# A change to a kernel

A Trainium2 kernel in raw Bass. Each change is traced through the code before it is run; then its result is given, and at the end why.

## The inputs

From the reference program:

~~~python
D_MODEL = 1024
BATCH = 1
SEQ = 256
DEPTH = 2
N_Q_HEADS = 16
N_KV_HEADS = 4
HEAD_DIM = D_MODEL // N_Q_HEADS
Q_PER_KV = N_Q_HEADS // N_KV_HEADS
WINDOW = 128
ATTN_BLOCK = 128
QKV_WIDTH = (N_Q_HEADS + 2 * N_KV_HEADS) * HEAD_DIM
N_BUCKETS = 32
MAX_DISTANCE = 128
SSM_EXPAND = 2
D_INNER = SSM_EXPAND * D_MODEL
SSM_HEAD_DIM = 64
N_SSM_HEADS = D_INNER // SSM_HEAD_DIM
N_SSM_GROUPS = 4
SSM_HEADS_PER_GROUP = N_SSM_HEADS // N_SSM_GROUPS
D_STATE = 128
CONV_WIDTH = 4
SSM_CHUNK = 128
D_XBC = D_INNER + 2 * N_SSM_GROUPS * D_STATE
D_IN_PROJ = D_INNER + D_XBC + N_SSM_HEADS
D_FF = 7 * D_MODEL // 2
N_EXPERTS = 8
TOP_K = 2
N_ATTN_LAYERS = (DEPTH + 1) // 2
N_SSM_LAYERS = DEPTH // 2
NORM_EPS = 1e-6
kernel_name = 'swa_sink_ssd_moe_hybrid'
_drawn_inputs = setup_inputs
def setup_inputs(seed: int = 0) -> dict:
    key = jax.random.key(seed)
    ks = jax.random.split(key, 24)
    f32 = jnp.float32
    nrm = lambda k, shape, sc: jax.random.normal(k, shape, f32) * sc
    na, nm = N_ATTN_LAYERS, N_SSM_LAYERS
    dt0 = jnp.exp(jax.random.uniform(ks[13], (nm, N_SSM_HEADS), f32)
                  * (math.log(0.1) - math.log(0.001)) + math.log(0.001))
    dt0 = jnp.maximum(dt0, 1e-4)
    return {
        'x': nrm(ks[0], (BATCH, SEQ, D_MODEL), 1.0),
        'c': nrm(ks[1], (BATCH, D_MODEL), 1.0),
        'ada_w': nrm(ks[2], (DEPTH, D_MODEL, 6 * D_MODEL), D_MODEL ** -0.5),
        'ada_b': nrm(ks[3], (DEPTH, 6 * D_MODEL), 0.02),
        'norm_gain': 1.0 + nrm(ks[4], (DEPTH, 2, D_MODEL), 0.1),
        'rel_bias': nrm(ks[5], (N_BUCKETS, N_Q_HEADS), 0.5),
        'attn_w_qkv': nrm(ks[6], (na, D_MODEL, QKV_WIDTH), D_MODEL ** -0.5),
        'attn_q_gain': 1.0 + nrm(ks[7], (na, HEAD_DIM), 0.1),
        'attn_k_gain': 1.0 + nrm(ks[8], (na, HEAD_DIM), 0.1),
        'attn_sinks': nrm(ks[9], (na, N_Q_HEADS), 0.5),
        'attn_w_o': nrm(ks[10], (na, N_Q_HEADS * HEAD_DIM, D_MODEL), (N_Q_HEADS * HEAD_DIM) ** -0.5),
        'ssm_w_in': nrm(ks[11], (nm, D_MODEL, D_IN_PROJ), D_MODEL ** -0.5),
        'ssm_conv_w': nrm(ks[12], (nm, CONV_WIDTH, D_XBC), CONV_WIDTH ** -0.5),
        'ssm_conv_b': nrm(ks[14], (nm, D_XBC), 0.02),
        'ssm_dt_bias': dt0 + jnp.log(-jnp.expm1(-dt0)),
        'ssm_a_log': jnp.log(jax.random.uniform(ks[15], (nm, N_SSM_HEADS), f32, 1.0, 16.0)),
        'ssm_d': 1.0 + nrm(ks[16], (nm, N_SSM_HEADS), 0.1),
        'ssm_norm_w': 1.0 + nrm(ks[17], (nm, D_INNER), 0.1),
        'ssm_w_out': nrm(ks[18], (nm, D_INNER, D_MODEL), D_INNER ** -0.5),
        'ffn_w_gu': nrm(ks[19], (na, D_MODEL, 2 * D_FF), D_MODEL ** -0.5),
        'ffn_w_down': nrm(ks[20], (na, D_FF, D_MODEL), D_FF ** -0.5),
        'moe_w_router': nrm(ks[21], (nm, D_MODEL, N_EXPERTS), D_MODEL ** -0.5),
        'moe_w_gu': nrm(ks[22], (nm, N_EXPERTS, D_MODEL, 2 * D_FF), D_MODEL ** -0.5),
        'moe_w_down': nrm(ks[23], (nm, N_EXPERTS, D_FF, D_MODEL), D_FF ** -0.5),
    }
def setup_inputs(seed=0):
    import zlib
    import numpy as np
    out = dict(_drawn_inputs(seed))
    spreads = {}
    factors = {'ssm_conv_b': 3.14, 'attn_sinks': 2.727}
    for name, (base, spread) in spreads.items():
        noise = np.random.default_rng([zlib.crc32(name.encode()), seed]).standard_normal(out[name].shape)
        drawn = base * np.exp(spread * noise) if base else spread * noise
        out[name] = jnp.asarray(drawn.astype(out[name].dtype))
    for name, factor in factors.items():
        out[name] = (out[name] * factor).astype(out[name].dtype)
    return out
~~~

## The kernel

This version passes the check below. Parts that the changes do not touch are left out, as marked.

~~~python
import math
import numpy as np
import concourse.bass as bass
from concourse import mybir
P = 128
D = 1024
SEQ = 256
T = SEQ // P
KD = D // P
HEADS, KV, HD = 16, 4, 64
GQ = HEADS // KV
QKV = (HEADS + 2 * KV) * HD
# ... lines 13 to 24 left out
HALF = 512
# ... lines 26 to 32 left out
EARLY = {"qkv": 3, "wo": 4, "ffn": 2, "proj": 3, "wout": 4}
# ... lines 34 to 38 left out
    if dist < exact:
        return dist
    return min(BUCKETS - 1, exact + int(math.log(dist / exact) / math.log(MAXDIST / exact) * (BUCKETS - exact)))
def shape_constants():
    i = np.arange(P)
    square = np.zeros((P, 6, P), np.float32)
    square[:, 5] = np.eye(P)[::-1]
    square[:, 0] = np.eye(P)
    square[:, 1] = 1
    square[:, 2] = i[:, None] <= i[None]
    square[:, 3] = i[:, None] < i[None]
    square[:, 4] = i[None]
    table = np.zeros((BUCKETS + 1, 3 * P), np.float32)
    for j in range(3 * P):
        dist = 2 * P - 1 - j
        table[bucket_of(dist) if 0 <= dist < WINDOW else BUCKETS, j] = 1
    return square.reshape(P, 6 * P), table
def build(nc, A, out, square_in, table_in, overflow_at=P, debug=None):
    f32, f32r, i32, u32 = mybir.dt.float32, mybir.dt.float32r, mybir.dt.int32, mybir.dt.uint32
    ACT = mybir.ActivationFunctionType
    ALU = mybir.AluOpType
    AX = mybir.AxisListType
    top = [(nc.sbuf_base + 31) // 32 * 32]
    def place(name, shape, dtype=f32, at=None):
        size = int(np.prod(shape[1:])) * 4
        if at is None:
            at = top[0]
            top[0] += (size + 31) // 32 * 32
        return nc.alloc_sbuf_tensor_at(name, shape, dtype, offset=at)
    def area(size):
        top[0] += size
        return top[0] - size
    raw = place("raw", [P, RAW, TW])
    w_hi = place("w_hi", [P, SPLIT, TW], f32r)
    w_lo = place("w_lo", [P, SPLIT, TW], f32r)
    x = place("x", [P, T, D])
    A_AT = area(2 * KD * SEQ * 4)
    U_AT = area(2 * FK * SEQ * 4)
    mod = place("mod", [P, 7, D])
    S_AT = area(2 * D * 4)
    square = place("square", [P, 5, P])
    F_AT = area(4096)
    bias_rows = place("bias_rows", [12, D])
    vecs = place("vecs", [P, P])
    cond = place("cond", [P, KD])
    cond_hi, cond_lo = (place(n, [P, KD], f32r) for n in ("cond_hi", "cond_lo"))
    ss, ms, rs = (place(n, [P, 2]) for n in ("ss", "ms", "rs"))
    flag = place("flag", [1, 1], i32)
    spare = place("spare", [P, 9])
    w_r = place("w_r", [P, KD, EXPERTS])
    comb = place("comb", [P, T, EXPERTS + 1])
    slot_of = place("slot_of", [P, T, EXPERTS + 1])
    assert top[0] <= nc.sbuf_usable_end, top[0]
    ident, ones, tri, tri_strict, column = (square[:, n, :] for n in range(5))
    rel_rows = place("rel_rows", [BUCKETS, HEADS], f32, A_AT + 512)
    vec_rows = place("vec_rows", [P, P], f32, A_AT)
    a_hi = place("a_hi", [P, KD, SEQ], f32r, A_AT)
    a_lo = place("a_lo", [P, KD, SEQ], f32r, A_AT + KD * SEQ * 4)
    ada = place("ada", [P, 2, D], f32, S_AT)
    hm = place("hm", [P, T, D], f32, S_AT)
    h_hi = place("h_hi", [P, FK, SEQ], f32r, U_AT)
    h_lo = place("h_lo", [P, FK, SEQ], f32r, U_AT + FK * SEQ * 4)
# ... lines 101 to 108 stand in the diff
    sc = place("sc", [P, 2, GQ * 2 * P], f32, U_AT + 40960)
    qk_square = place("qk_square", [P, T, HEADS * HD], f32, U_AT + 40960)
    p_t = [place("p_t0", [P, 1, GQ * P], f32, U_AT + 53248), place("p_t1", [P, 2, GQ * P], f32, U_AT + 49152)]
    k2 = place("k2", [P, T, KV, 2, HD], f32, U_AT + 53248)
    sinks = place("sinks", [P, HEADS], f32, F_AT)
    qk_gain = place("qk_gain", [P, 2, HD], f32, F_AT + 64)
    relb = place("relb", [BUCKETS + 1, HEADS], f32, F_AT + 576)
    table = place("table", [BUCKETS + 1, 3 * P], f32, F_AT + 640)
    reltab = place("reltab", [HEADS, 3 * P], f32, F_AT + 2176)
    NQK = HEADS + KV
    qk_ss = place("qk_ss", [P, T, NQK], f32, F_AT + 3712)
    stat = place("stat", [P, 2, 4, GQ], f32, F_AT + 3872)
    z_s = place("z_s", [P, T, DI], f32, U_AT)
    xbc = place("xbc", [P, T, XBC], f32, U_AT + 16384)
    b_t = place("b_t", [P, SG, SEQ], f32, U_AT + 40960)
    c_t = place("c_t", [P, SG, SEQ], f32, U_AT + 45056)
    u_pad = place("u_pad", [P, 2, 2, SEQ + TAPS], f32, S_AT)
    cv = place("cv", [P, 2, 2, SEQ], f32, U_AT + 49152)
    dec = place("dec", [P, 2, HG * P], f32, U_AT + 49152)
    xd = place("xd", [P, 2, HG * SHD], f32, A_AT)
    xde = place("xde", [P, 2, HG * SHD], f32, A_AT + 4096)
    y_tmp = place("y_tmp", [P, HG * SHD], f32, S_AT)
    y_sq = place("y_sq", [P, HG * SHD], f32, S_AT + 2048)
    state = place("state", [P, SG, HG * SHD], f32, A_AT + 8192)
    w_dt = place("w_dt", [P, KD, SH], f32, F_AT)
    w_dt_hi = place("w_dt_hi", [P, KD, SH], f32r, S_AT + 4160)
    w_dt_lo = place("w_dt_lo", [P, KD, SH], f32r, S_AT + 5184)
    srow = place("srow", [P, 3, SH], f32, F_AT + 1024)
    dt = place("dt", [P, T, SH], f32, F_AT + 1408)
    dt_a = place("dt_a", [P, T, SH], f32, F_AT + 1664)
    dt_e = place("dt_e", [P, T, SH], f32, F_AT + 1920)
    acs = place("acs", [P, 2 * T, SH], f32, F_AT + 2176)
    acs_e = place("acs_e", [P, T, SH], f32, F_AT + 2688)
    end_e = place("end_e", [P, T, SH], f32, F_AT + 2944)
    cbm = place("cbm", [P, P], f32, F_AT + 3200)
    yss = place("yss", [P, T, SG], f32, F_AT + 3712)
    y_hi = place("y_hi", [P, DI // P, SEQ], f32r, A_AT)
    y_lo = place("y_lo", [P, DI // P, SEQ], f32r, U_AT)
    EH = FK * P * 4
    e_hi = place("e_hi", [P, FK, P], f32r, U_AT)
    e_lo = place("e_lo", [P, FK, P], f32r, U_AT + EH)
    t_hi = place("t_hi", [P, T, D], f32r, U_AT + 2 * EH)
    t_lo = place("t_lo", [P, T, D], f32r, U_AT + 2 * EH + 8192)
    y_sum = place("y_sum", [P, T, D], f32, U_AT + 2 * EH + 16384)
    pick = place("pick", [P, T, P], f32r, U_AT + 2 * EH + 24576)
    put = place("put", [P, T, P], f32r, U_AT + 2 * EH + 25600)
    g_hi = place("g_hi", [P, KD, P], f32r, A_AT)
    g_lo = place("g_lo", [P, KD, P], f32r, A_AT + 4096)
    yd_hi = place("yd_hi", [P, D], f32r, A_AT + 8192)
    yd_lo = place("yd_lo", [P, D], f32r, A_AT + 12288)
    w_r_hi = place("w_r_hi", [P, KD, EXPERTS], f32r, F_AT + 2816)
    w_r_lo = place("w_r_lo", [P, KD, EXPERTS], f32r, F_AT + 3072)
    lg = place("lg", [P, T, EXPERTS], f32, F_AT + 2304)
    mx = place("mx", [P, T, 8], f32, F_AT + 2368)
    mi = place("mi", [P, T, 8], u32, F_AT + 2432)
    mif = place("mif", [P, T, 8], f32, F_AT + 2496)
    oh = place("oh", [P, T, 2, EXPERTS], f32, F_AT + 2560)
    tw = place("tw", [P, T, 3], f32, F_AT + 2688)
    msk = place("msk", [P, T, EXPERTS], f32, F_AT + 2720)
    cmax = place("cmax", [P, 1], f32, F_AT + 2784)
    acc = [nc.alloc_psum_tensor(f"acc{n}", [P, 2 * HALF], f32) for n in range(3)]
    xb = [nc.alloc_psum_tensor(f"xb{n}", [P, HALF], f32) for n in range(2)]
    rel_dram = nc.dram_tensor("rel_scratch", (HEADS, 3 * P), f32, kind="Internal").ap()
    def r32(ap):
        return ap.bitcast(f32)
    sem = nc.alloc_semaphore
    raw_ready = [sem(f"raw_ready{n}") for n in range(RAW)]
    raw_used = sem("raw_used")
    hi_ready = sem("hi_ready")
    w_used = sem("w_used")
    acc_full = sem("acc_full")
    acc_done = [sem(f"acc_done{n}") for n in range(3)]
    xb_full = sem("xb_full")
    xb_done = [sem(f"xb_done{n}") for n in range(2)]
    xb_hi = sem("xb_hi")
    dve_step = sem("dve_step")
    act_step = sem("act_step")
    ld_square, ld_rows, ld_vecs, ld_x, ld_tab, ld_att, ld_bias, ld_mix, ld_norm, ld_router, st_rel, st_out = (
        sem(n) for n in ("ld_square", "ld_rows", "ld_vecs", "ld_x", "ld_tab", "ld_att", "ld_bias", "ld_mix",
                         "ld_norm", "ld_router", "st_rel", "st_out"))
    relb_set, cond_ready, ada_ready, ld_gain = (
        sem(n) for n in ("relb_set", "cond_ready", "ada_ready", "ld_gain"))
    ss_ready, ms_ready, root_ready, hm_ready, x_ready = (
        sem(n) for n in ("ss_ready", "ms_ready", "root_ready", "hm_ready", "x_ready"))
    qk_sq, qk_ms, qk_root, qk_ready, max_ready, exp_ready, p_ready = (
        sem(n) for n in ("qk_sq", "qk_ms", "qk_root", "qk_ready", "max_ready",
                         "exp_ready", "p_ready"))
    small_hi, small_lo = sem("small_hi"), sem("small_lo")
    gate_ready = sem("gate_ready")
    z_ready, u_ready, cv_ready, cs_ready, norm_free = (
        sem(n) for n in ("z_ready", "u_ready", "cv_ready", "cs_ready", "norm_free"))
    dtv_ready, dte_ready, dta_ready, acs_ready, acse_ready = (
        sem(n) for n in ("dtv_ready", "dte_ready", "dta_ready", "acs_ready", "acse_ready"))
    d_ready, e_ready, mt_ready, y_ready, yss_ready, yms_ready, yroot, yn_ready = (
        sem(n) for n in ("d_ready", "e_ready", "mt_ready", "y_ready", "yss_ready", "yms_ready",
                         "yroot", "yn_ready"))
    t_hi_ready, t_lo_ready, tw_in, tw_exp, mask_ready, route_ready = (
        sem(n) for n in ("t_hi_ready", "t_lo_ready", "tw_in", "tw_exp", "mask_ready", "route_ready"))
    pick_ready, put_ready, yd_hi_ready, yd_lo_ready, final_step = (
        sem(n) for n in ("pick_ready", "put_ready", "yd_hi_ready", "yd_lo_ready", "final_step"))
    def ada_before(s):
        return min(n_ada, s * n_ada // (BODY - KD))
    def ada_after(s):
        return ada_before(s + 1) != ada_before(s)
    n_ada = 6 * KD
    raw0, spl0, pc0, pr0 = {}, {}, {}, {}
    at = [0, 0, 0, 0]
    for stage, raws, splits, pieces, pairs in (
        ("start", 0, 0, 2, 0), ("ada", 2 * KD, 2 * KD, 0, 2), ("norm0", 0, 0, 4, 0),
        ("qkv", 12, 12, 0, 4), ("heads", 0, 0, 6 + 2, 0), ("attend", 4 * KD, 0, 20 + 6, 12),
        ("wo", KD, KD, 0, 2), ("norm1", 0, 0, 4, 0),
        ("ffn", BODY + n_ada, BODY, 2 * FJ + 12, 2 * FJ + 2), ("norm2", 0, 0, 4, 0),
        ("proj", 5 * KD, 5 * KD, 1 + 22 + 1, 10),
        ("ssd", 0, 0, 8, 16), ("ynorm", 0, 0, 8, 0), ("wout", 2 * KD, 2 * KD, 0, 2),
        ("norm3", 0, 0, 4, 0), ("route", 0, 0, 2, 0), ("moe", 0, 0, 0, 0),
    ):
        raw0[stage], spl0[stage], pc0[stage], pr0[stage] = at
        at = [a + b for a, b in zip(at, (raws, splits, pieces, pairs))]
    def body_pieces(mixture):
        after = {}
        for j in range(FJ):
            after.setdefault(KD * (j + 1) + 3, []).extend(("h", j, t) for t in range(1 if mixture else T))
        if mixture:
            for n in range(2 * T):
                after.setdefault(2 * KD + 4 + 2 * n, []).append(("scatter", n // 2, n % 2))
            after.setdefault(3 * KD + 4, []).append(("put",))
            for n in range(4):
                after.setdefault(FJ * KD + 8 + 4 * n, []).append(("gather", n // 2, n % 2))
        else:
            done = 0
            for s in range(BODY):
                if ada_after(s):
                    done += 1
                    if done % KD == 0:
                        c = done // KD - 1
                        after.setdefault(min(s + 1, BODY - 1), []).extend(("ada", c, n) for n in range(2))
        order, n = {}, 0
        for s in sorted(after):
            order[s] = [(n + m, *what) for m, what in enumerate(after[s])]
            n += len(after[s])
        return order
    PIECES = {False: body_pieces(False), True: body_pieces(True)}
    assert sum(len(v) for v in PIECES[True].values()) == 16
    assert sum(len(v) for v in PIECES[False].values()) == 2 * FJ + 12
    def pieces_read_after(mixture, s):
        last = s == BODY - 1
        found = list(PIECES[mixture].get(s - LEAD, []))
        if last:
            for later in range(s - LEAD + 1, BODY):
                found += PIECES[mixture].get(later, [])
        return found
    UNITS = [(g, b) for g in range(KV) for b in range(T)]
# ... lines 261 to 265 left out
    att_piece, out_piece, bias_piece, n = {}, {}, {0: pc0["heads"] + 6}, pc0["attend"]
    for u, (g, b) in enumerate(UNITS):
# ... lines 268 to 272 left out
        if u < KV - 1:
# ... lines 274 to 276 left out
    assert n + 1 == pc0["wo"]
    def turn_piece(t, part):
        return pc0["heads"] + (2 * T + t if part == 2 else 2 * t + part)
# ... lines 280 to 295 left out
    sums_piece = pc0["proj"] + 2
    cv_piece, n = {("f", 0): pc0["proj"] + 1}, pc0["proj"] + 3
# ... lines 298 to 300 left out
    assert n == pc0["ssd"]
# ... lines 302 to 304 left out
    class Body:
        def __init__(self, mixture, e=0, rnd=0):
            self.mixture, self.e = mixture, e
            self.tiles = 1 if mixture else T
            if mixture:
                self.raw = raw0["moe"] + rnd * EXPERTS * BODY
                self.spl = spl0["moe"] + rnd * EXPERTS * BODY
                self.pc = pc0["moe"] + rnd * ROUND_PIECES + 4
                self.pr = pr0["moe"] + rnd * EXPERTS * (FJ + 1)
                self.rnd = rnd
            else:
                self.raw, self.spl, self.pc, self.pr, self.rnd = raw0["ffn"], spl0["ffn"], pc0["ffn"], pr0["ffn"], 0
        def raw_no(self, s):
            extra = 0 if self.mixture else ada_before(s)
            return self.raw + s + extra
        def pair(self, j, t):
            if not self.mixture:
                n = self.pr + T * j + t
                return n % 3, n // 3
            q = 2 if j == FJ else j % 2
            used = pair_uses0[q] + self.rnd * EXPERTS * moe_uses[q] + (0 if j == FJ else j // 2)
            return q, used + self.e * moe_uses[q]
        def full(self, j):
            return self.spl + KD * (j + 1) + self.e * BODY
    def rep(e, per):
        return e * per
    def swiglu_source(w_gu, w_down, s):
        if s < FJ * KD:
            j, k = divmod(s, KD)
            return w_gu[k * P:(k + 1) * P, :].rearrange("p (h n) -> p h n", h=2)[:, :, j * HALF:(j + 1) * HALF]
        k = s - FJ * KD
        return w_down[k * P:(k + 1) * P, :]
    block = nc.Block()
    with block:
        @block.sync
        def _(sp):
            def load(no, src, e=0):
                if no >= RAW:
                    sp.wait_ge(raw_used, no - RAW + 1 + rep(e, BODY))
                dst = raw[:, no % RAW, :]
                if len(src.shape) == 3:
                    dst = dst.rearrange("p (h n) -> p h n", h=src.shape[1])
                sp.dma_start(dst, src).then_inc(raw_ready[no % RAW], 16)
            def row(src, n):
                return bass.AP(src.tensor, src.offset, [[0, P], [1, n]])
            sp.dma_start(square[:, :, :], square_in[:, 0:5 * P].rearrange("p (n m) -> p n m", n=5)).then_inc(ld_square, 16)
            sp.dma_start(reversal, square_in[:, 5 * P:6 * P]).then_inc(ld_square, 16)
            sp.dma_start(vec_rows[0:KD, :], A["c"].rearrange("b (k p) -> (b k) p", p=P)).then_inc(ld_vecs, 16)
            sp.dma_start(vec_rows[KD:KD + TAPS * CH, :], A["ssm_conv_w"][0].rearrange("t (k p) -> (t k) p", p=P)).then_inc(ld_vecs, 16)
            sp.dma_start(vec_rows[KD + TAPS * CH:P, :], A["ssm_conv_b"].rearrange("b (k p) -> (b k) p", p=P)).then_inc(ld_vecs, 16)
            sp.dma_start(table[:, :], table_in).then_inc(ld_tab, 16)
            sp.dma_start(rel_rows[:, :], A["rel_bias"]).then_inc(ld_tab, 16)
            sp.dma_start(bias_rows[:, :], A["ada_b"].rearrange("l (g n) -> (l g) n", n=D)).then_inc(ld_rows, 16)
            sp.dma_start(x[:, :, :], A["x"][0].rearrange("(t p) n -> p t n", p=P)).then_inc(ld_x, 16)
            sp.dma_start(w_r[:, :, :], A["moe_w_router"][0].rearrange("(k p) n -> p k n", p=P)).then_inc(ld_router, 16)
            sp.dma_start(sinks[:, :], row(A["attn_sinks"], HEADS)).then_inc(ld_att, 16)
            sp.dma_start(qk_gain[:, 0, :], row(A["attn_q_gain"], HD)).then_inc(ld_att, 16)
            sp.dma_start(qk_gain[:, 1, :], row(A["attn_k_gain"], HD)).then_inc(ld_att, 16)
            def ada_load(layer, no, i):
                c, k = divmod(i, KD)
                load(no, A["ada_w"][layer, k * P:(k + 1) * P, c * D:(c + 1) * D])
            no = 0
            for i in range(2 * KD):
                ada_load(0, no, i)
                no += 1
                if i == KD:
                    for half in range(2):
                        sp.dma_start(mod[:, 1 + 3 * half, :], row(A["norm_gain"][0, half:half + 1, :], D)).then_inc(ld_gain, 16)
                    sp.wait_ge(xb_done[1], 1)
                    sp.dma_start(rel_dram, reltab[:, :]).then_inc(st_rel, 16)
            w = A["attn_w_qkv"][0]
            for k in range(KD):
                load(no, w[k * P:(k + 1) * P, 0:D])
                no += 1
# ... lines 379 to 391 stand in the diff
                load(no, A["attn_w_o"][0, k * P:(k + 1) * P, :])
                no += 1
            if debug == "x0":
                sp.wait_ge(x_ready, T)
                sp.dma_start(out[0].rearrange("(t p) n -> p t n", p=P), x[:, :, :]).then_inc(st_out, 16)
                sp.wait_ge(st_out, 16)
                return
            n = 0
            for s in range(BODY):
                load(no, swiglu_source(A["ffn_w_gu"][0], A["ffn_w_down"][0], s))
                no += 1
                if s == RAW:
                    sp.wait_ge(hm_ready, 4 * T)
                    for c in range(6):
                        src = A["norm_gain"][1, c // 3:c // 3 + 1, :] if IS_SCALE[c] else A["ada_b"][1:2, c * D:(c + 1) * D]
                        sp.dma_start(mod[:, MOD_SLOT[1][c], :], row(src, D)).then_inc(ld_gain, 16)
                if ada_after(s):
                    ada_load(1, no, n)
                    n += 1
                    no += 1
            if debug == "x1":
                sp.wait_ge(x_ready, 2 * T)
                sp.dma_start(out[0].rearrange("(t p) n -> p t n", p=P), x[:, :, :]).then_inc(st_out, 16)
                sp.wait_ge(st_out, 16)
                return
            w = A["ssm_w_in"][0]
            for i in range(5 * KD):
                g, k = PROJ_GROUPS[i // KD], i % KD
                load(no, w[k * P:(k + 1) * P, g * TW:(g + 1) * TW])
                no += 1
                if i == KD - 1:
                    sp.wait_ge(x_ready, 2 * T)
                    sp.dma_start(w_dt[:, :, :], w[:, 5 * TW:NPROJ].rearrange("(k p) n -> p k n", p=P)).then_inc(ld_mix, 16)
                    for r, name in enumerate(("ssm_dt_bias", "ssm_a_log", "ssm_d")):
                        sp.dma_start(srow[:, r, :], row(A[name], SH)).then_inc(ld_mix, 16)
            sp.wait_ge(norm_free, 1)
            sp.dma_start(mod[:, 0:2, :], bass.AP(A["ssm_norm_w"].tensor, 0, [[0, P], [1, DI]])).then_inc(ld_norm, 16)
            for k in range(2 * KD):
                load(no, A["ssm_w_out"][0, k * P:(k + 1) * P, :])
                no += 1
            if debug == "x2":
                sp.wait_ge(x_ready, 3 * T)
                sp.dma_start(out[0].rearrange("(t p) n -> p t n", p=P), x[:, :, :]).then_inc(st_out, 16)
                sp.wait_ge(st_out, 16)
                return
            assert no == raw0["moe"]
            def experts(rnd):
                with sp.Fori(0, EXPERTS) as e:
                    for s in range(BODY):
                        load(raw0["moe"] + rnd * EXPERTS * BODY + s,
                             swiglu_source(A["moe_w_gu"][0, e], A["moe_w_down"][0, e], s), e)
            experts(0)
            sp.wait_ge(route_ready, 1)
            most = sp.value_load(flag[0:1, 0:1], min_val=0, max_val=SEQ)
            with sp.If(most > overflow_at):
                experts(1)
            sp.wait_ge(x_ready, 3 * T + 1)
            sp.dma_start(out[0].rearrange("(t p) n -> p t n", p=P), x[:, :, :]).then_inc(st_out, 16)
            sp.wait_ge(st_out, 16)
        @block.scalar
        def _(act):
            steps = [0]
            def own(ins):
# ... lines 455 to 469 left out
            def piece(c):
                act.wait_ge(xb_full, c + 1)
                return xb[c % 2]
            def gemm(stage, evacuate, groups, after=None):
# ... lines 474 to 479 left out
                for gi, n_tiles in enumerate(groups):
# ... lines 481 to 490 left out
            def norm_root(n):
                warm(ACT.Sqrt)
                if n == 0:
                    act.wait_ge(ld_x, 16)
# ... lines 495 to 500 left out
            def norm(n, stage):
                if n:
                    norm_root(n)
                for hf in range(2):
                    for t in range(T):
                        b = piece(pc0[stage] + T * hf + t)
# ... lines 507 to 524 left out
            early_hi("qkv")
            norm(0, "norm0")
            def qkv_out(g, pr):
                lo, n = (0, D) if g == 0 else (D, QKV - D)
                for t in range(T):
                    act.activation(qkv[:, t, lo:lo + n], acc[(pr + t) % 3][:, 0:n], ACT.Copy).then_inc(acc_done[(pr + t) % 3], 1)
            QK_PARTS = ((slice(0, HEADS), slice(0, D)), (slice(HEADS, NQK), slice(D, NQK * HD)))
            def qk_squares(part):
                for n in range(pr0["qkv"] + T * part, pr0["qkv"] + T * (part + 1)):
# ... lines 534 to 537 left out
                act.activation(qk_square[:, :, 0:cols.stop - cols.start], qkv[:, :, cols], ACT.Square).then_inc(qk_sq, 1)
# ... lines 539 to 547 left out
            gemm("qkv", qkv_out, (KD, KD // 2), qk_steps)
# ... lines 549 to 562 left out
            def exps(u):
# ... lines 564 to 566 left out
                for i in range(GQ):
# ... lines 568 to 582 left out
            for u in range(8):
# ... lines 584 to 588 left out
                if u < KV - 1:
# ... lines 590 to 597 left out
            def body(B):
                e = B.e
                for s in range(BODY):
# ... lines 601 to 610 left out
                    for c, kind, *which in pieces_read_after(B.mixture, s):
                        c += B.pc
                        if kind == "h":
                            act.wait_ge(xb_full, c + 1 + rep(e, 16))
# ... lines 615 to 617 left out
                        elif kind == "put":
                            act.wait_ge(xb_full, c + 1 + rep(e, 16))
                            act.activation(put[:, :, :], xb[c % 2][:, 0:T * P].rearrange("p (t m) -> p t m", t=T),
                                           ACT.Copy).then_inc(xb_done[c % 2], 1)
                        elif kind == "gather" and which[0] == 0:
                            act.wait_ge(xb_full, c + 1 + rep(e, 16))
# ... lines 624 to 639 left out
            def mixer_steps(i):
                if i == DT_AT - 1:
                    act.wait_ge(ld_mix, 64)
# ... lines 643 to 686 left out
            act.wait_ge(ld_router, 16)
            act.activation(w_r_hi[:, :, :], w_r[:, :, :], ACT.Copy).then_inc(small_hi, 1)
            early_hi("wout")
            def y_turned(q):
                for t in range(T):
                    b = piece(pc0["ynorm"] + T * q + t)
# ... lines 693 to 703 left out
            def first_gather(rnd):
                for q in range(2):
                    c = pc0["moe"] + rnd * ROUND_PIECES + q
# ... lines 707 to 720 left out
        def _(dve):
# ... lines 722 to 740 left out
            def ada_piece(c, n, pc):
                dve.wait_ge(xb_full, pc + 1)
# ... lines 743 to 759 left out
            def norm(n, stage):
# ... lines 761 to 770 left out
                def turned_lo(m):
                    hf, t = divmod(m, T)
                    part = (slice(None), slice(4 * hf, 4 * hf + 4), slice(t * P, (t + 1) * P))
                    piece_lo(pc0[stage] + m, (a_hi[part], a_lo[part]))
# ... lines 775 to 797 left out
            dve.wait_ge(ld_tab, 32)
# ... lines 799 to 825 left out
            early_lo("qkv")
# ... lines 827 to 829 left out
            qk_heads = qkv[:, :, 0:NQK * HD].rearrange("p t (h d) -> p t h d", d=HD)
# ... lines 831 to 840 left out
            def qk_steps(i):
# ... lines 842 to 844 left out
                if i == KD + 2:
                    dve.wait_ge(qk_root, 1)
                    qk_scale(slice(0, HEADS))
                    dve.wait_ge(ld_att, 48)
# ... lines 849 to 851 left out
            gemm("qkv", (KD, KD // 2), qk_steps)
# ... lines 853 to 856 left out
            for t in range(T):
                for twice in range(2):
                    dve.tensor_tensor(k2[:, t, :, twice, :], qk_heads[:, t, HEADS:NQK, :],
                                      qk_gain[:, 1:2, :].to_broadcast([P, KV, HD]), ALU.mult).then_inc(qk_ready, 1)
            def unit_scores(u):
# ... lines 862 to 868 left out
                s3 = sc[:, u % 2, 0:GQ * w].rearrange("p (i m) -> p i m", i=GQ)
                sink = sinks[:, GQ * g:GQ * (g + 1)].rearrange("p (i o) -> p o i", o=2)
                top_, exit_ = (stat[:, u % 2, q, :].rearrange("p (o i) -> p o i", o=2) for q in (0, 3))
                for o in range(2):
                    own(dve.scalar_tensor_tensor(s3[:, 2 * o:2 * o + 2, :],
                                                 acc[n % 3][:, o * HALF:o * HALF + 2 * w].rearrange("p (i m) -> p i m", i=2), HD ** -0.5,
                                                 bias[:, GQ * g + 2 * o:GQ * g + 2 * o + 2, (1 - blk) * P:2 * P], ALU.mult, ALU.add))
# ... lines 876 to 880 left out
            def unit_probs(u):
# ... lines 882 to 884 left out
                s3 = sc[:, u % 2, 0:GQ * w].rearrange("p (i m) -> p i m", i=GQ)
# ... lines 886 to 888 left out
                dve.tensor_tensor(s3, s3, total.unsqueeze(2).to_broadcast([P, GQ, w]), ALU.mult).then_inc(p_ready, 1)
# ... lines 890 to 898 left out
            for u in range(8):
                if u < 7:
                    if u:
                        dve.wait_ge(xb_full, att_piece[u - 1] + UNITS[u - 1][1] + 1)
# ... lines 903 to 921 left out
            def body(B):
                e = B.e
                ada_n = 0
                for s in range(BODY):
# ... lines 926 to 944 left out
                    for c, kind, *which in pieces_read_after(B.mixture, s):
# ... lines 946 to 957 left out
                        elif kind == "gather" and which[0] == 1:
                            dve.wait_ge(xb_full, c + 1 + rep(e, 16))
# ... lines 960 to 969 left out
            def build_pick(col, rnd):
                for t in range(T):
                    dve.tensor_scalar(pick[:, t, :], column, slot_of[:, t, bass.ds(col, 1)],
                                      None, ALU.is_equal).then_inc(pick_ready, 1)
            def scatter_sum(c, t, hf, col, e=0):
                dve.wait_ge(xb_full, c + 1 + rep(e, 16))
                dve.wait_ge(xb_done[c % 2], c // 2 + rep(e, 8))
                dst = y_sum[:, t, hf * HALF:(hf + 1) * HALF]
                dve.scalar_tensor_tensor(dst, xb[c % 2][:, :], comb[:, t, bass.ds(col, 1)], dst, ALU.mult, ALU.add).then_inc(xb_done[c % 2], 1)
# ... lines 979 to 988 left out
            def dt_sum():
                dve.wait_ge(ld_mix, 64)
                c = pc0["proj"]
                dve.wait_ge(xb_full, c + 1)
# ... lines 993 to 1001 left out
            def run_sums():
                c = sums_piece
                dve.wait_ge(xb_full, c + 1)
# ... lines 1005 to 1008 left out
            def convolve(q):
                c = cv_piece["f", q]
                dve.wait_ge(xb_done[c % 2], c // 2 + 1)
                if q >= 2:
                    dve.wait_ge(cs_ready, q - 1)
                    if q - 2 < 8:
                        dve.wait_ge(xb_full, cv_piece["b", q - 2] + 1)
# ... lines 1016 to 1050 left out
            for q in range(2):
                dve.wait_ge(xb_done[q], (pc0["ssd"] + 1 - q) // 2)
# ... lines 1053 to 1066 left out
            def unit_mid(u):
                c, g = SUNITS[u]
                pc = pc0["ssd"] + u
                dve.wait_ge(xb_full, pc + 1)
# ... lines 1071 to 1109 left out
            dve.wait_ge(ld_norm, 16)
# ... lines 1111 to 1117 left out
            def y_turned(q):
                for t in range(T):
                    part = (slice(None), slice(4 * q, 4 * q + 4), slice(t * P, (t + 1) * P))
                    piece_lo(pc0["ynorm"] + T * q + t, (y_hi[part], y_lo[part]))
# ... lines 1122 to 1133 left out
            dve.wait_ge(xb_full, pc0["route"] + 1)
            b = xb[pc0["route"] % 2]
            own(dve.tensor_copy(lg[:, :, :], b[:, 0:T * EXPERTS].rearrange("p (t m) -> p t m", t=T)))
            dve.sem_inc(xb_done[pc0["route"] % 2], 1)
# ... lines 1138 to 1158 left out
            c = pc0["route"] + 1
            dve.wait_ge(xb_full, c + 1)
# ... lines 1161 to 1169 left out
            def experts(rnd):
                if rnd:
                    for q in range(2):
                        dve.wait_ge(xb_done[q], (pc0["moe"] + ROUND_PIECES + 1 - q) // 2)
# ... lines 1174 to 1177 left out
                for q in range(2):
                    c = pc0["moe"] + rnd * ROUND_PIECES + 2 + q
                    dve.wait_ge(xb_full, c + 1)
# ... lines 1181 to 1185 left out
                for n in range(4):
                    scatter_sum(pc0["moe"] + rnd * ROUND_PIECES + 4 + 16 * EXPERTS + n, n // 2, n % 2, EXPERTS)
# ... lines 1188 to 1191 left out
            for q in range(2):
                dve.wait_ge(xb_done[q], (pc0["moe"] + ROUND_PIECES + 1 - q) // 2)
# ... lines 1194 to 1200 left out
        def _(pe):
# ... lines 1202 to 1209 left out
            def weight_tile(w, parts, pairs, lhs, tiles, first, last, e=0, no=0):
# ... lines 1211 to 1213 left out
                for t in range(tiles):
                    if first:
                        open_pair(*pairs[t])
                    for m, (k, to, col) in enumerate(parts):
# ... lines 1218 to 1222 left out
                for t in range(tiles):
                    for m, (k, to, col) in enumerate(parts):
# ... lines 1225 to 1228 left out
            def gemm(stage, groups, lhs, after=None, rows_of=None):
                i = 0
                for gi, tiles in enumerate(groups):
                    pr = pr0[stage] + T * gi
                    pairs = [((pr + t) % 3, (pr + t) // 3) for t in range(T)]
                    for n, parts in enumerate(tiles):
# ... lines 1235 to 1242 left out
            def turn(c, src, n):
                b = open_piece(c)
                for m in range(n):
                    mm = pe.transpose(b[:, m * P:(m + 1) * P], src(m), ident)
                mm.then_inc(xb_full, 1)
            def norm(n, stage):
                for hf in range(2):
                    for t in range(T):
                        m = T * hf + t
                        pe.wait_ge(hm_ready, 2 * T * n + m + 1)
                        turn(pc0[stage] + m, lambda m: hm[:, t, (4 * hf + m) * P:(4 * hf + m + 1) * P], 4)
                turned(stage, 0)
            def turned(stage, hf):
                for c in range(pc0[stage] + T * hf, pc0[stage] + T * (hf + 1)):
                    pe.wait_ge(xb_done[c % 2], c // 2 + 1)
            def pieces_on(q, c):
                return (c + 1 - q) // 2
            pe.wait_ge(ld_square, 32)
            pe.wait_ge(ld_vecs, 48)
            pe.transpose(xb[0][:, 0:P], vec_rows[:, :], ident).then_inc(xb_full, 1)
            pe.wait_ge(relb_set, 3)
            pe.wait_ge(ld_tab, 32)
            pe.matmul(xb[1][0:HEADS, 0:3 * P], relb[:, :], table[:, :], start=True, stop=True).then_inc(xb_full, 1)
            pe.wait_ge(ld_rows, 16)
            def one_ada(c, n, pc):
                b = open_piece(pc)
                cols = slice(n * HALF, (n + 1) * HALF)
                if IS_SCALE[c]:
                    pe.matmul(b[:, :], ident[0:12, 6 + c:7 + c].to_broadcast([12, P]), bias_rows[:, cols], start=True, stop=False)
                pe.matmul(b[:, :], ones, ada[:, c % 2, cols], start=not IS_SCALE[c], stop=True).then_inc(xb_full, 1)
                if n == 1:
                    pe.wait_ge(xb_full, pc + 1)
                    pe.sem_inc(ada_ready, 1)
            HALVES = (slice(0, HALF), slice(HALF, 2 * HALF))
            def ada_bias(c):
                pair = ada_pair(c)
                open_pair(pair % 3, pair // 3)
                for cols in HALVES:
                    pe.matmul(acc[pair % 3][:, cols], ident[0:12, c:c + 1].to_broadcast([12, P]), bias_rows[:, cols],
                              start=True, stop=False)
            def ada_sum(c):
                ada_bias(c)
                pe.wait_ge(raw_used, raw0["attend"] + (c - 1) * KD)
                for cols in HALVES:
                    mm = pe.matmul(acc[ada_pair(c) % 3][:, cols], ones, ada[:, c % 2, cols], start=False, stop=True)
                mm.then_inc(ada_ready, 1)
            def ada_tiles():
                for i in range(2 * KD):
                    c, k = divmod(i, KD)
                    no, w, pair = raw0["ada"] + i, spl0["ada"] + i, ada_pair(c)
                    if k == 0:
                        ada_bias(c)
                    pe.wait_ge(hi_ready, w + 1)
                    halves = [(acc[pair % 3][:, cols], w_hi[:, w % SPLIT, cols], w_lo[:, w % SPLIT, cols])
                              for cols in HALVES]
                    for part in (cond_hi, cond_lo):
                        for o, hi, lo in halves:
                            pe.matmul(o, part[:, k:k + 1].to_broadcast([P, P]), hi, start=False, stop=False)
                    pe.wait_ge(raw_used, no + 1)
                    for o, hi, lo in halves:
                        mm = pe.matmul(o, cond_hi[:, k:k + 1].to_broadcast([P, P]), lo, start=False, stop=k == KD - 1)
                    mm.then_inc(w_used, 1)
            pe.wait_ge(cond_ready, 3)
            ada_tiles()
# ... lines 1307 to 1315 stand in the diff
                for part in range(2):
                    turn(turn_piece(t, part), lambda m: qkv[:, t, (4 * part + m) * P:(4 * part + m + 1) * P], 4)
# ... lines 1318 to 1324 stand in the diff
            def scores(u):
                g, blk = UNITS[u]
                w = P * (blk + 1)
                n = score_pair(u)
                o = open_pair(n % 3, n // 3)
                for i in range(GQ):
                    hh = HD * (i % 2)
                    at_ = HALF * (i % 2) + w * (i // 2)
                    mm = pe.matmul(o[:, at_:at_ + w], q_t[hh:hh + HD, (GQ * g + i) // 2, blk * P:(blk + 1) * P],
                                   k_t[hh:hh + HD, g, 0:w], start=True, stop=True)
                mm.then_inc(acc_full, 1)
            def turn_probs(u):
                g, blk = UNITS[u]
                w = P * (blk + 1)
                pe.wait_ge(p_ready, u + 1)
                for kc in range(blk + 1):
                    turn(att_piece[u] + kc, lambda m: sc[:, u % 2, m * w + kc * P:m * w + (kc + 1) * P], GQ)
            def attend(u):
                g, blk = UNITS[u]
                for kc in range(blk + 1):
                    c = att_piece[u] + kc
                    pe.wait_ge(xb_done[c % 2], c // 2 + 1)
                o = open_piece(out_piece[u])
                for odd in range(2):
                    for kc in range(blk + 1):
                        probs = p_t[blk][:, kc, 2 * P * odd:2 * P * (odd + 1)].rearrange("p (i m) -> p i m", i=2)
                        mm = pe.matmul(o[HD * odd:HD * (odd + 1), 0:2 * P].rearrange("p (i m) -> p i m", i=2),
                                       qkv[:, kc, D + KV * HD + g * HD:D + KV * HD + (g + 1) * HD], probs,
                                       start=kc == 0, stop=kc == blk)
                mm.then_inc(xb_full, 1)
            scores(0)
            scores(1)
            for u in range(8):
                if u:
                    attend(u - 1)
                turn_probs(u)
                if u < 6:
                    scores(u + 2)
                if u < KV - 1:
                    bias_turn(u + 1)
                if u and u % 2 == 0:
                    ada_sum(1 + u // 2)
            attend(7)
            ada_sum(5)
            for q in range(2):
                pe.wait_ge(xb_done[q], pieces_on(q, pc0["wo"]))
            gemm("wo", [[wide(k) for k in range(KD)]], (a_hi, a_lo))
            if debug == "x0":
                return
            norm(1, "norm1")
            def body(B):
                e = B.e
                per = 16 if B.mixture else 0
                gu = (g_hi, g_lo) if B.mixture else (a_hi, a_lo)
                hid = (e_hi, e_lo) if B.mixture else (h_hi, h_lo)
                for s in range(BODY):
                    if s < FJ * KD:
                        j, k = divmod(s, KD)
                        first, last, lhs = k == 0, k == KD - 1, gu
                    else:
                        j, k = FJ, s - FJ * KD
                        first, last, lhs = k == 0, k == FK - 1, hid
# ... lines 1387 to 1401 left out
                    for c, kind, *which in PIECES[B.mixture].get(s, []):
                        c += B.pc
                        if kind == "h":
# ... lines 1405 to 1410 left out
                            mm.then_inc(xb_full, 1)
# ... lines 1412 to 1420 left out
                        elif kind == "put":
# ... lines 1422 to 1424 left out
                            mm.then_inc(xb_full, 1)
                        elif kind == "gather":
                            gather(c, which[0], which[1], e, per, B.rnd)
            def scatter(c, t, hf, e, per):
# ... lines 1429 to 1431 left out
                pe.matmul(b[:, :], put[:, t, :], yd_lo[:, cols], start=False, stop=True).then_inc(xb_full, 1)
            def gather(c, low, hf, e, per, rnd):
# ... lines 1434 to 1441 left out
                mm.then_inc(xb_full, 1)
# ... lines 1443 to 1460 left out
            def dt_product():
                pe.wait_ge(small_hi, 1)
                pe.wait_ge(small_lo, 1)
                b = open_piece(pc0["proj"])
                narrow(b, w_dt_hi, w_dt_lo, SH).then_inc(xb_full, 1)
            def run_sums():
# ... lines 1467 to 1470 left out
                mm.then_inc(xb_full, 1)
# ... lines 1472 to 1490 left out
            def unit_in(u):
# ... lines 1492 to 1498 left out
                pc = pc0["ssd"] + u
                b = open_piece(pc)
                pe.matmul(b[:, 0:P], b_t[:, g, c * P:(c + 1) * P], c_t[:, g, c * P:(c + 1) * P], start=True, stop=True).then_inc(xb_full, 1)
# ... lines 1502 to 1520 left out
            def y_turn(q):
                for t in range(T):
                    pe.wait_ge(yn_ready, T * q + t + 1)
                    turn(pc0["ynorm"] + T * q + t, lambda m: xbc[:, t, (4 * q + m) * P:(4 * q + m + 1) * P], 4)
            def y_stands(q):
                for c in range(pc0["ynorm"] + T * q, pc0["ynorm"] + T * (q + 1)):
# ... lines 1527 to 1541 left out
            b = open_piece(pc0["route"])
            narrow(b, w_r_hi, w_r_lo, EXPERTS).then_inc(xb_full, 1)
            pe.wait_ge(mask_ready, 1)
            b = open_piece(pc0["route"] + 1)
# ... lines 1546 to 1549 left out
            pe.matmul(b[:, 2 * EXPERTS:3 * EXPERTS], ones, msk[:, 1, :], start=False, stop=True).then_inc(xb_full, 1)
            def experts(rnd):
                pe.wait_ge(route_ready, rnd + 1)
                pe.wait_ge(t_lo_ready, T)
                for n in range(4):
                    gather(pc0["moe"] + rnd * ROUND_PIECES + n, n // 2, n % 2, 0, 0, rnd)
# ... lines 1556 to 1558 left out
                for n in range(4):
                    scatter(pc0["moe"] + rnd * ROUND_PIECES + 4 + 16 * EXPERTS + n, n // 2, n % 2, 0, 0)
# ... lines 1561 to 1579 left out
~~~

## The check

Each version is built for the chip and then run in the instruction-level simulator with its race detector on. The run must end, and the outputs must be finite and agree with the reference within bounds. A version can fail by a data race, a semaphore race, a deadlock, NaN or inf, wrong values, a read of memory that it has not written, or a refusal by the build. The simulator fills memory that was never written with NaN and refuses most reads of bytes that still belong to an earlier tile.

## Change 1, to the kernel above

~~~diff
--- before.py
+++ after.py
@@ -101,8 +101,8 @@
     h = place("h", [P, T, HALF], f32, F_AT)
     qkv = place("qkv", [P, T, QKV], f32, U_AT)
     bias = place("bias", [P, HEADS, 2 * P], f32, U_AT + 12288)
-    bias_rev = place("bias_rev", [P, KV, GQ, 2 * P], f32, A_AT)
-    BIAS_PLACE = (0, 2, 1, 3)
+    bias_rev = [place(f"bias_rev{g}", [P, GQ, 2 * P], f32, at_)
+                for g, at_ in enumerate((S_AT, S_AT + 4096, A_AT + 2048, A_AT + 10240))]
     reversal = mod[:, 6, 0:P]
     q_t = place("q_t", [P, KD, SEQ], f32, U_AT + 28672)
     k_t = place("k_t", [P, KV, SEQ], f32, U_AT + 36864)
@@ -379,13 +379,18 @@
             for k in range(0, KD, 2):
                 load(no, w[k * P:(k + 2) * P, D:QKV].rearrange("(h p) n -> p h n", h=2))
                 no += 1
+            def bias_load(g):
+                sp.dma_start(bias_rev[g][:, :, :],
+                             bass.AP(rel_dram.tensor, g * GQ * 3 * P, [[1, P], [3 * P, GQ], [1, 2 * P]])).then_inc(ld_bias, 16)
+            sp.wait_ge(st_rel, 16)
+            sp.wait_ge(xb_full, pc0["qkv"])
+            for g in (0, 1):
+                bias_load(g)
             for i in range(2 * KD, 6 * KD):
                 if i == 2 * KD + RAW:
-                    sp.wait_ge(st_rel, 16)
                     sp.wait_ge(w_used, spl0["heads"])
-                    for g in range(KV):
-                        sp.dma_start(bias_rev[:, BIAS_PLACE[g], :, :],
-                                     bass.AP(rel_dram.tensor, g * GQ * 3 * P, [[1, P], [3 * P, GQ], [1, 2 * P]])).then_inc(ld_bias, 16)
+                    for g in (2, 3):
+                        bias_load(g)
                 ada_load(0, no, i)
                 no += 1
             for k in range(KD):
@@ -1307,9 +1312,11 @@
             norm(0, "norm0")
             gemm("qkv", [[wide(k) for k in range(KD)], [[(k, 0, 0), (k + 1, 0, HALF)] for k in range(0, KD, 2)]], (a_hi, a_lo), rows_of="norm0")
             def bias_turn(g):
+                if g == 2:
+                    pe.wait_ge(ld_bias, 16 * KV)
                 for m in range(2):
                     pe.matmul(open_piece(bias_piece[g] + m)[:, :], reversal,
-                              bias_rev[:, BIAS_PLACE[g], 2 * m:2 * m + 2, :].rearrange("p k m -> p (k m)"),
+                              bias_rev[g][:, 2 * m:2 * m + 2, :].rearrange("p k m -> p (k m)"),
                               start=True, stop=True).then_inc(xb_full, 1)
             for t in range(T):
                 pe.wait_ge(qk_ready, t + 1)
@@ -1318,7 +1325,7 @@
             for t in range(T):
                 pe.wait_ge(qk_ready, T + 2 * t + 2)
                 turn(turn_piece(t, 2), lambda m: k2[:, t, m].rearrange("p a d -> p (a d)"), 4)
-            pe.wait_ge(ld_bias, 16 * KV)
+            pe.wait_ge(ld_bias, 16 * 2)
             bias_turn(0)
             for q in range(2):
                 pe.wait_ge(xb_done[q], pieces_on(q, pc0["attend"]))
~~~

### Trace

**Step 1. The hunks.**
- Hunk 1: `bias_rev` becomes four tensors of `[P, GQ, 2 * P]`, at `S_AT`, `S_AT + 4096`, `A_AT + 2048` and `A_AT + 10240`. `BIAS_PLACE` goes.
- Hunk 2 (sync): `bias_load(g)` reads `rel_dram` and increments `ld_bias` by 16. Groups 0 and 1 now go out after `st_rel` and `xb_full >= pc0["qkv"]`, before the attend loads. Groups 2 and 3 stay at `i == 2 * KD + RAW`, behind `w_used`.
- Hunk 3 (PE): `bias_turn` takes `bias_rev[g]`, and for `g == 2` waits `ld_bias >= 64`.
- Hunk 4 (PE): the wait before `bias_turn(0)` falls from 64 to 32.

**Step 2. Sizes and bounds.** Each `bias_rev[g]` is 4 × 256 × 4 = 4096 bytes per partition. `S_AT = area(2 * D * 4)` is 8192 bytes, so groups 0 and 1 fill it exactly. The A area is 2 × 8 × 256 × 4 = 16384 bytes. Group 2 occupies 2048 to 6144 and group 3 occupies 10240 to 14336, both inside. No area grows. The slice `bias_rev[g][:, 2 * m:2 * m + 2, :]` gives 512 contiguous fp32 columns, which is one PSUM bank, so the matmul operand keeps its old shape.

**Step 3. Does loading into S_AT overwrite a live `hm`?** The same bytes hold `hm`, read by `norm(0, "norm0")` on PE through `turn(pc0[stage] + m, ...)`. The piece counters are start 2 and norm0 4, so `pc0["qkv"] = 6`. Before qkv, `xb_full` is raised by the `vec_rows` transpose, the `relb` matmul and four norm transposes, which is 6. The increment sits on the last transpose of each piece, and the Trainium skill's PSUM page says engine-attached updates fire on completion. `sp.wait_ge(xb_full, pc0["qkv"])` therefore orders the load after every printed PE read of `hm`, and each of those reads followed DVE's `hm` writes through `hm_ready`. The printed accesses are closed by that wait.

**Step 4. Can the new sync waits block for ever?** `st_rel` is raised by the earlier `sp.dma_start(rel_dram, reltab[:, :])`, already issued. `xb_full` reaches 6 from norm0, which needs the 16 ada tiles; their loads come earlier in the queue. The qkv loads are also already issued at this point. The attend loads delayed behind these waits are not needed for norm0. No cycle appears.

**Step 5. Is `ada` written into S_AT while `bias_rev[0]` or `[1]` is still to be read?** `ada[:, 0]` overlays group 0 and `ada[:, 1]` overlays group 1. PE reads `ada[:, c % 2]` for c = 2 at u = 2 and for c = 3 at u = 4. `bias_turn(0)` precedes the attend loop, and `bias_turn(1)` runs at the end of u = 0. The DVE loop prints `dve.wait_ge(xb_full, att_piece[u - 1] + UNITS[u - 1][1] + 1)`. At u = 2 this covers PE's `turn_probs(1)`, which is issued after `bias_turn(1)`. The DVE lines that begin the c = 2 accumulation are left out, so its first write cannot be placed; no finding is rested on it.

**Step 6. Groups 2 and 3 against the A area.** They are issued after `w_used >= spl0["heads"]` = 16 + 12 = 28, and each `w_used` increment rides on the last matmul of a weight tile, so qkv's reads of `a_hi` and `a_lo` are over. The attend output of group g should land in k rows 2g and 2g + 1: group 0 in bytes 0 to 2048 of each half, group 1 in 2048 to 4096. `bias_turn(2)` runs at u = 1 and `bias_turn(3)` at u = 2. `attend(2)`, the first unit of group 1, runs at u = 3, later on PE. Group 0's output misses bytes 2048 to 6144 and 10240 to 14336. That placement looks deliberate and fits, although the output copies are left out.

**Step 7. What can satisfy `ld_bias >= 32`?** Before the change there was one wait, for 64, the total of all four DMAs, which only full completion can meet. Now PE does:
- `pe.wait_ge(ld_bias, 16 * 2)` before `bias_turn(0)`;
- `pe.wait_ge(ld_bias, 16 * KV)` at `g == 2`.

The increments come from four DMAs on one semaphore. The question is whether anything orders the completion of groups 0 and 1 before the issue of groups 2 and 3. The sync sequence is: `bias_load(0)`, `bias_load(1)`, then RAW ada loads, each possibly behind `raw_used`, then `sp.wait_ge(w_used, spl0["heads"])`, then `bias_load(2)` and `bias_load(3)`. No line waits on `ld_bias` on the sync queue. `raw_used` speaks of weight tiles and `w_used` of matmuls.

**Step 8. Does PE's own progress supply the missing order?** `w_used` reaches 28 at the last qkv matmul. The PE queue then runs the head turns, and only afterwards meets the 32 wait. So 28 comes before that wait, and sync may issue groups 2 and 3 while PE has not yet passed it. The loads of groups 0 and 1 need not have finished: nothing in the qkv gemm reads them. The DMA page of the Trainium skill states that completion is not FIFO per issuing engine, that a semaphore climbs one engine at a time, and that two DMAs in flight sharing one semaphore let a wait pass before the earlier one has landed.

**Step 9. Following it with numbers.** Suppose group 0 has posted 16 and group 1 has posted 10, with six engines outstanding. Groups 2 and 3 are issued and post 6 between them. `ld_bias` is 32, and PE passes into `bias_turn(0)` and later `bias_turn(1)`, which has no further wait of its own. `bias_rev[1]` may then be read with partitions not landed. So the wait of 32 can be met by different sets of increments. The usual timing would hide this, since the qkv gemm gives the first two loads a long lead, but a race detector judges order rather than timing. The final wait for 64 is a full total and is sound.

**Step 10. Comparison with other partial waits.** `ld_gain` also has two batches, but the second batch is issued behind `sp.wait_ge(hm_ready, 4 * T)`, far downstream of norm users of the first. The raw loads use one semaphore per slot, `raw_ready[no % RAW]`, with reuse behind `raw_used`. The new `ld_bias` split has no such edge.

**Step 11. Weighing.** Sizes, operand legality, progress and the printed overlays hold. The remaining fault is the shared `ld_bias`: the threshold 32 can be reached by increments of groups 2 and 3, since no line orders their issue after groups 0 and 1 complete. The absence of that edge holds on every schedule, while the stale data it permits appears only on some. The forecast is a semaphore race at `pe.wait_ge(ld_bias, 16 * 2)`; a data race on `bias_rev[0]` or `bias_rev[1]` would be its consequence.

Verdict before the run: it fails with a semaphore race (chance of passing: 14 in 100).

### Result

The version failed with a semaphore race.

~~~text
SemaphoreRace: PE (I-7021) waits for semaphore $131 ld_bias >= 32, which can be met by SP (I-210) (incremented it to 16), SP (I-211) (incremented it to 32) and also by SP (I-237) (incremented it to 48), SP (I-238) (incremented it to 64): on hardware the wait may pass after either.
~~~

## Trying a fix

Steps 7 to 9 found this fault. In the message, I-210 and I-211 are groups 0 and 1, raising `ld_bias` to 16 and 32; I-237 and I-238 are groups 2 and 3, at 48 and 64; PE's I-7021 is the wait before `bias_turn(0)`. A repair must order the second pair after the first pair's increments; a wait on the issuing queue does so.

~~~diff
--- before.py
+++ after.py
@@ -390,4 +390,5 @@
                 if i == 2 * KD + RAW:
                     sp.wait_ge(w_used, spl0["heads"])
+                    sp.wait_ge(ld_bias, 16 * 2)
                     for g in (2, 3):
                         bias_load(g)
~~~

With sync waiting for 32, the increments of groups 2 and 3 come after those that PE's wait counts, so 32 can only mean groups 0 and 1; 64 remains the full total. No deadlock arises: the first two loads are already issued and wait for nothing further. What remains is a data race hidden so far, chiefly the left-out `ada` writes over `bias_rev[0]` and `bias_rev[1]`, whose likely place is after the reads. Chance of passing: 87 in 100.

The patched version passed the check.

The run confirms that the wait on sync removes the semaphore race and that no data race showed behind it; the patched version was not run on a chip. It cures the fault and keeps the early loads. The sync queue now stalls there until the first pair has landed, the later `ada_load`s with it. "must order the second pair" is too strong: an order after PE's wait, or a semaphore for each pair, would also do. The forecast's place for the `ada` writes guessed at left-out lines.

## Why change 1 failed

By the Trainium skill's DMA page, completion is not FIFO per issuing engine, and DMAs in flight on one semaphore can let a wait pass before the earlier one has landed. Before the change the only printed wait on this semaphore was for the full total. Without a repair a chip could, by that page, read `bias_rev[0]` or `bias_rev[1]` before they land (not run).

The trace in hindsight. The forecast was right, and steps 7 and 8 decided it. Step 9's counts, 16 + 10 + 6 = 32, recount correctly. Step 10's "far downstream of norm users of the first" rests on left-out lines, since no wait on `ld_gain` is printed; step 6's output placement is a stated guess, and step 5 leaves DVE's first `ada` write open. Steps 6 and 8 also place the qkv `w_used` increments on the tiles' last matmuls from left-out lines; only `ada_tiles` prints one. The patched version keeps the same buffer places, so the simulator, though not a chip, clears the doubts of steps 5 and 6. The data race that step 11 named as a consequence goes with the wait on sync.

To carry over. When one batch of DMAs on a shared semaphore is split and a wait for only the first batch is added, check that the second batch's increments are ordered after the first batch's or after that wait; otherwise they can meet the threshold, and the split needs one of these orders or a semaphore for each batch.
